# A change to a kernel

A Trainium2 kernel in raw Bass. Each change is traced through the code before it is run; then its result is given, and at the end why.

## The inputs

From the reference program:

~~~python
D_MODEL = 1024
BATCH = 1
SEQ = 256
DEPTH = 2
PLE_DIM = 256
EPS = 1e-6
N_ATTN_HEADS = 8
N_BUCKETS = 32
MAX_DISTANCE = 128
SC_WIDTH = D_MODEL // 2
CONV_WIDTH = 3
SWA_HEADS = N_ATTN_HEADS
SWA_KV_HEADS = 2
SWA_HEAD_DIM = (D_MODEL // 2) // SWA_HEADS
SWA_WINDOW = 128
SWA_BLOCK = 128
SWA_Q_WIDTH = SWA_HEADS * SWA_HEAD_DIM
SWA_KV_WIDTH = SWA_KV_HEADS * SWA_HEAD_DIM
D_IN_EVEN = 3 * SC_WIDTH + SWA_Q_WIDTH + 2 * SWA_KV_WIDTH
MOBA_HEADS = N_ATTN_HEADS
MOBA_HEAD_DIM = D_MODEL // MOBA_HEADS
MOBA_BLOCK = 256
MOBA_TOPK = 3
MOBA_Q_CHUNK = 32
D_FF = ((8 * D_MODEL // 3 + 127) // 128) * 128
N_EXPERTS = 8
TOP_K = 2
D_FF_EXPERT = 7 * D_MODEL // 2
N_EVEN = (DEPTH + 1) // 2
N_ODD = DEPTH // 2
kernel_name = "hybrid_conv_swa_moba_moe_trunk"
_drawn_inputs = setup_inputs
def setup_inputs(seed: int = 0) -> dict:
    key = jax.random.key(seed)
    ks = iter(jax.random.split(key, 40))
    f32 = jnp.float32
    def dense(shape, fan_in):
        return jax.random.normal(next(ks), shape, f32) * (fan_in ** -0.5)
    def gain(shape):
        return 1.0 + 0.05 * jax.random.normal(next(ks), shape, f32)
    return {
        "x": jax.random.normal(next(ks), (BATCH, SEQ, D_MODEL), f32),
        "p": jax.random.normal(next(ks), (DEPTH, BATCH, SEQ, PLE_DIM), f32),
        "rel_bias": 0.5 * jax.random.normal(next(ks), (N_BUCKETS, N_ATTN_HEADS), f32),
        "final_norm": gain((D_MODEL,)),
        "e_norm_mix": gain((N_EVEN, D_MODEL)),
        "e_w_in": dense((N_EVEN, D_MODEL, D_IN_EVEN), D_MODEL),
        "e_conv_w": dense((N_EVEN, CONV_WIDTH, SC_WIDTH), CONV_WIDTH),
        "e_sinks": 0.5 * jax.random.normal(next(ks), (N_EVEN, SWA_HEADS), f32),
        "e_w_out": dense((N_EVEN, SC_WIDTH + SWA_Q_WIDTH, D_MODEL), SC_WIDTH + SWA_Q_WIDTH),
        "e_norm_ffn": gain((N_EVEN, D_MODEL)),
        "e_ffn_gate": dense((N_EVEN, D_MODEL, D_FF), D_MODEL),
        "e_ffn_up": dense((N_EVEN, D_MODEL, D_FF), D_MODEL),
        "e_ffn_down": dense((N_EVEN, D_FF, D_MODEL), D_FF),
        "e_norm_ple": gain((N_EVEN, D_MODEL)),
        "e_ple_gate": dense((N_EVEN, D_MODEL, D_MODEL), D_MODEL),
        "e_ple_proj": dense((N_EVEN, PLE_DIM, D_MODEL), PLE_DIM),
        "o_norm_mix": gain((N_ODD, D_MODEL)),
        "o_w_qkv": dense((N_ODD, D_MODEL, 3 * D_MODEL), D_MODEL),
        "o_w_o": dense((N_ODD, D_MODEL, D_MODEL), D_MODEL),
        "o_norm_ffn": gain((N_ODD, D_MODEL)),
        "o_router": dense((N_ODD, D_MODEL, N_EXPERTS), D_MODEL),
        "o_exp_gate": dense((N_ODD, N_EXPERTS, D_MODEL, D_FF_EXPERT), D_MODEL),
        "o_exp_up": dense((N_ODD, N_EXPERTS, D_MODEL, D_FF_EXPERT), D_MODEL),
        "o_exp_down": dense((N_ODD, N_EXPERTS, D_FF_EXPERT, D_MODEL), D_FF_EXPERT),
        "o_norm_ple": gain((N_ODD, D_MODEL)),
        "o_ple_gate": dense((N_ODD, D_MODEL, D_MODEL), D_MODEL),
        "o_ple_proj": dense((N_ODD, PLE_DIM, D_MODEL), PLE_DIM),
    }
def setup_inputs(seed=0):
    import zlib
    import numpy as np
    out = dict(_drawn_inputs(seed))
    spreads = {}
    factors = {'e_sinks': 4.742, 'o_norm_ple': 66.872, 'e_norm_ple': 3.262, 'o_norm_mix': 2.96}
    for name, (base, spread) in spreads.items():
        noise = np.random.default_rng([zlib.crc32(name.encode()), seed]).standard_normal(out[name].shape)
        drawn = base * np.exp(spread * noise) if base else spread * noise
        out[name] = jnp.asarray(drawn.astype(out[name].dtype))
    for name, factor in factors.items():
        out[name] = (out[name] * factor).astype(out[name].dtype)
    return out
~~~

## The kernel

This version passes the check below. Parts that the changes do not touch are left out, as marked.

~~~python
from contextlib import ExitStack
import numpy as np
import concourse.bass as bass
from concourse import mybir
F32 = mybir.dt.float32
F32R = mybir.dt.float32r
I32 = mybir.dt.int32
U32 = mybir.dt.uint32
ALU = mybir.AluOpType
ACT = mybir.ActivationFunctionType
AX = mybir.AxisListType.X
P = 128
SEQ, D, HEADS, BUCKETS, PLE = 256, 1024, 8, 32, 256
TT = SEQ // P
KC = D // P
# ... lines 16 to 20 left out
SWA_D, SWA_KV, SWA_WINDOW = 64, 2, 128
# ... lines 22 to 31 left out
Q0_T, KV_T, CONV_T = 0, 2, 3
OUT0_T = 9
# ... lines 34 to 42 left out
C_IDENT, C_TRI, C_IOTA, C_ONES = 0, P, 2 * P, 3 * P
C_BEFORE = 4 * P
C_EIDX = C_BEFORE + EXPERTS * EXPERTS
# ... lines 46 to 62 left out
    for layer, reach in ((0, SWA_WINDOW), (1, SEQ)):
# ... lines 64 to 68 left out
def trunk(nc, x, p, rel_bias, final_norm, e_norm_mix, e_w_in, e_conv_w, e_sinks, e_w_out,
# ... lines 70 to 77 left out
    with ExitStack() as ctx:
        def sb(name, shape, dt=F32):
            return ctx.enter_context(nc.sbuf_tensor(name, shape, dt))
        def sem(name):
            return ctx.enter_context(nc.semaphore(name))
# ... lines 83 to 89 left out
        m_hi = sb("m_hi", [P, KC, SEQ], F32R)
# ... lines 91 to 112 left out
        work = sb("work", [P, 6 * D])
        gain_rows = work[0:6, 0:D]
        rdiag = score[:, 0, 0:SEQ]
        hg = work[:, 4 * D:6 * D].rearrange("p (t n) -> p t n", t=TT)
        gated_up = work[:, 2 * HALF:3 * HALF]
        proj1 = bias[:, 0:6].rearrange("p h m -> p (h m)")[:, 0:2 * D].rearrange("p (b n) -> p b n", b=4)
        oh = work[0:BUCKETS + 1, 4224:4992]
        taps = work[0:3 * SC // P, 4992:5120]
# ... lines 121 to 127 stand in the diff
        conv_a = work[:, 3712:4224].rearrange("p (j t) -> p j t", j=2)
        q1T = work[:, 0:2 * D].rearrange("p (j t) -> p j t", j=HEADS)
        k1T = work[:, 2 * D:4 * D].rearrange("p (j t) -> p j t", j=HEADS)
        v1 = work[:, 4 * D:6 * D].rearrange("p (t n) -> p t n", t=TT)
        silu = work[:, 0:HALF]
        hid = work[:, HALF:2 * HALF]
        hid_sb = hid
        sig = work[:, 2 * D:4 * D].rearrange("p (b n) -> p b n", b=4)
        xg_sb = work[:, D:2 * D]
        zero_rows = work[:, 4 * D:5 * D]
        y_of = [[xn[:, 0], xn[:, 1]], [work[:, D:2 * D], work[:, 5 * D:6 * D]]]
        y_sb = work[:, 2 * D:3 * D]
        pick = work[:, 3 * D:3 * D + 2 * P].rearrange("p (t s) -> p t s", t=TT)
        pick_g = work[:, 3 * D + 2 * P:3 * D + 4 * P].rearrange("p (t s) -> p t s", t=TT)
        place = work[:, 3 * D + 4 * P:3 * D + 6 * P]
        route = work[:, 4 * D:5 * D]
        logitT = work[0:2 * EXPERTS, 5 * D:5 * D + SEQ]
        ffn_silu = work[:, 0:D].rearrange("p (t n) -> p t n", t=TT)
        ffn_hid = work[:, D:2 * D].rearrange("p (t n) -> p t n", t=TT)
        ffn_hi = [m_hi[:, 4 * i:4 * i + 4] for i in range(2)]
        ffn_lo = [m_lo[:, 4 * i:4 * i + 4] for i in range(2)]
        hidT_hi = m_hi[:, 0:2].rearrange("p a (b s) -> p (a b) s", b=2)
        hidT_lo = m_lo[:, 0:2].rearrange("p a (b s) -> p (a b) s", b=2)
        tail_hi = m_hi[:, 2:4].rearrange("p a (b s) -> p (a b) s", b=2)
# ... lines 152 to 158 left out
        ident = cst[:, C_IDENT:C_IDENT + P]
        iota = cst[:, C_IOTA:C_IOTA + P]
        E = EXPERTS
# ... lines 162 to 177 left out
        before = cst[:, C_BEFORE:C_EIDX].rearrange("p (e f) -> p e f", e=E)
# ... lines 179 to 187 left out
        bank = [ctx.enter_context(nc.psum_tensor(f"bank{i}", [P, HALF], F32)) for i in range(8)]
        tile_loaded = [sem(f"tile_loaded{i}") for i in range(RAW)]
        hi_made, lo_made, tile_used = sem("hi_made"), sem("lo_made"), sem("tile_used")
# ... lines 191 to 195 left out
        rrow_ready, rrow_made, rows_scaled = sem("rrow_ready"), sem("rrow_made"), sem("rows_scaled")
        diag_ready, diag_copied = sem("diag_ready"), sem("diag_copied")
        diag_stored = sem("diag_stored")
        bias_loaded = [sem("bias_loaded0"), sem("bias_loaded1")]
        taps_ready, taps_made = sem("taps_ready"), sem("taps_made")
        pT_ready, p_hi_made, p_lo_made = sem("pT_ready"), sem("p_hi_made"), sem("p_lo_made")
        r_weighted, r_hi_made, r_lo_made = sem("r_weighted"), sem("r_hi_made"), sem("r_lo_made")
        memsets_done = sem("memsets_done")
# ... lines 204 to 209 stand in the diff
        scores_ready, negmax_ready, exp_made = sem("scores_ready"), sem("negmax_ready"), sem("exp_made")
        probs_ready, probT_ready, probT_made = sem("probs_ready"), sem("probT_ready"), sem("probT_made")
        oT_ready, oT_hi_made, oT_lo_made = sem("oT_ready"), sem("oT_hi_made"), sem("oT_lo_made")
        silu_made, hid_made = sem("silu_made"), sem("hid_made")
        hid_turned, hid_hi_made, hid_lo_made = sem("hid_turned"), sem("hid_hi_made"), sem("hid_lo_made")
        gated_made = sem("gated_made")
        sig_made, proj_made = sem("sig_made"), sem("proj_made")
        logitT_ready, logitT_made = sem("logitT_ready"), sem("logitT_made")
# ... lines 218 to 244 left out
        def by_group(tile, regrouped):
            if regrouped:
                v = tile.rearrange("p (k j g d) -> p g k j d", k=4, j=4, g=SWA_KV)
            else:
                v = tile.rearrange("p (k g j d) -> p g k j d", k=4, g=SWA_KV, j=4)
            return [v[:, g] for g in range(SWA_KV)]
        def head_out(layer, hd, dst):
            if layer == 0:
                lanes = slice(SWA_D * (hd % 2), SWA_D * (hd % 2) + SWA_D)
                return dst[lanes, 4 + hd // 2, :], bank[7][lanes, 0:SEQ]
            return dst[:, hd, :], bank[7][:, 0:SEQ]
# ... lines 256 to 259 left out
        BANKS = [2 * t + half for half, t in QUARTERS]
        TURN_BANKS = {0: (4, 5, 6, 7), 1: (4, 5, 6, 7), 2: (4, 6, 5, 7), 3: (4, 6, 5, 7), 4: (4, 5, 6, 7), 5: (0, 1, 2, 3)}
        def wait_sum(eng, done, b, n):
            eng.wait_ge(*((tile_used, n + 1) if b == 3 else (sum_ready, 3 * done + BANKS.index(b) + 1)))
        @block.sync
        def _(sp):
# ... lines 266 to 280 left out
            load(KV_T, cols_of(w_in, 4 * SC, 2 * P))
            for i in range(2):
                for part, first in enumerate((SC, 2 * SC, 0)):
                    load(CONV_T + 3 * i + part, cols_of(w_in, first + i * 2 * P, 2 * P))
            for i in range(4):
                load(OUT0_T + i, rows_of(e_w_out[0], i))
# ... lines 287 to 348 left out
            for q in (2, 0, 3, 1):
                (half, t), cols = QUARTERS[q], slice(q // 2 * HALF, (q // 2 + 1) * HALF)
# ... lines 351 to 354 left out
        def _(pool):
# ... lines 356 to 378 left out
            def sum_experts(*pairs):
                for n in (4, 2, 1):
                    for src, dst in pairs:
                        lead = (slice(None),) * (len(src.shape) - 1)
                        to = src[lead + (slice(0, n),)] if n > 1 else dst
                        ins = pool.tensor_tensor(to, src[lead + (slice(0, n),)], src[lead + (slice(n, 2 * n),)], ALU.add)
                    link(ins)
            def rank_experts():
                link(pool.tensor_tensor(over_pairs, before, over.unsqueeze(1).broadcast_to((P, E, E)), ALU.mult))
# ... lines 388 to 458 left out
        def _(act):
# ... lines 460 to 463 left out
            def split(n, slot=None, rounds=None):
# ... lines 465 to 467 left out
                act.activation(w_hi[:, slot % SPLIT], raw[:, slot], ACT.Copy).then_inc(hi_made, 1)
            def load_table(use, function):
                act.activation(table_probe[:, use:use + 1], cst[0:1, 0:1], function)
            def step(n, slot=None, rounds=None):
                act.wait_ge(tile_used, n + 1)
                split(n + SPLIT if slot is None else None, None if slot is None else (slot + SPLIT) % RAW, rounds)
            def square(i, q):
                half, t = QUARTERS[q] if i else (q % 2, q // 2)
                act.wait_ge(*((h_ready, 4 * (i - 1) + q + 1) if i else (x_loaded[t], 16)))
                at = slice(half * HALF, (half + 1) * HALF)
                act.activation(xn[:, t, at], h[:, t, at], ACT.Square, scale=(2 * D) ** -0.5,
                               accum_out=ssq[:, half, t:t + 1]).then_inc(squares_made, 1)
            def highs(i, half):
                for g in range(2 * half, 2 * half + 2):
                    act.wait_ge(xT_ready, 4 * i + g + 1)
                    if i == 4:
                        act.activation(x_hi[:, 2 * g:2 * g + 2, :], bank[TURN_BANKS[i][g]][:, :].rearrange("p (k t) -> p k t", k=2),
                                       ACT.Copy).then_inc(x_hi_made, 2)
                        continue
                    for k in range(2 * g, 2 * g + 2):
                        act.activation(x_hi[:, k, :], bank[TURN_BANKS[i][g]][:, (k % 2) * SEQ:(k % 2 + 1) * SEQ], ACT.Copy,
                                       scale=gainT[:, k, i:i + 1]).then_inc(x_hi_made, 1)
            def norm(i, between):
                if i == 0:
                    for q in range(4):
                        square(i, q)
                    for l in range(2):
                        act.wait_ge(diag_ready, l + 1)
                        act.activation(diag[:, l * DIAGS:(l + 1) * DIAGS], bank[2 + l][0:HEADS, 0:DIAGS], ACT.Copy).then_inc(diag_copied, 1)
# ... lines 497 to 499 left out
                    highs(i, 1)
                    return
                for half in range(2):
                    highs(i, half)
                    square(i, 2 * half)
                    square(i, 2 * half + 1)
                    if half == 0 and i != 4:
                        between()
# ... lines 508 to 514 stand in the diff
                    s, st = score[:, a % 2], stat[:, a % 2]
                    act.wait_ge(negmax_ready, a + 1)
                    act.activation(s[:, 0:P], s[:, 0:P], ACT.Exp, bias=st[:, 1, 0:1], accum_out=st[:, 2, 0:1])
                    if layer == 0:
                        act.activation(st[:, 3, :], st[:, 1, :], ACT.Exp, bias=sink[:, hd:hd + 1])
                    act.activation(s[:, P:DIAGS], s[:, P:DIAGS], ACT.Exp, bias=st[:, 1, 1:2],
                                   accum_out=st[:, 2, 1:2]).then_inc(exp_made, 1)
                def output(hd):
                    act.wait_ge(oT_ready, first + hd + 1)
                    dst, src = head_out(layer, hd, m_hi)
                    act.activation(dst, src, ACT.Copy).then_inc(oT_hi_made, 1)
                if layer == 1:
                    lead()
                exponentials(0)
                exponentials(1)
                if layer == 0:
                    lead()
                for hd in range(HEADS):
                    extra(hd)
                    if layer == 1 and hd % 2 and hd + 1 < HEADS:
                        exponentials(hd + 1)
                    if hd:
                        output(hd - 1)
                    act.wait_ge(probT_ready, first + hd + 1)
# ... lines 539 to 544 stand in the diff
            def split_q(n):
                act.wait_ge(tile_loaded[n], 16)
                for dst, src in zip(by_group(w_hi[:, n], True), by_group(raw[:, n], False)):
                    ins = act.activation(dst, src, ACT.Copy)
                ins.then_inc(hi_made, 1)
            norm(0, lambda: split_q(0))
            split_q(1)
            split(KV_T)
            step(Q0_T)
            act.wait_ge(tile_used, Q0_T + 2)
            for j in range(4):
                act.activation(q0T[:, j], bank[j][:, 0:SEQ], ACT.Copy).then_inc(q0_made, 1)
# ... lines 557 to 589 stand in the diff
            def fstep(n):
                step(n, n % RAW, (n + SPLIT) // RAW)
            def ffn_block(b, n, cols=HALF, ups=2):
                count = TT * b
                for i in range(ups):
                    fstep(n + i)
                if count == 0:
                    act.wait_ge(rstd_made, 2)
                for t in range(TT):
# ... lines 599 to 603 left out
            def ffn_turned(b, parity, banks, cols=HALF):
                for t in range(TT):
                    act.wait_ge(hid_turned, TT * b + t + 1)
                    act.activation(ffn_hi[parity][:, 0:cols // P, t * P:(t + 1) * P],
                                   bank[banks[t]][:, 0:cols].rearrange("p (c t) -> p c t", t=P), ACT.Copy).then_inc(hid_hi_made, 1)
# ... lines 609 to 639 left out
            norm(2, lambda: step(PLE0_T - 1))
# ... lines 641 to 643 left out
            for i in range(3):
                step(PLE0_T + i)
            load_table(1, ACT.Sigmoid)
            sigmoids(2, PLE0_T + 4)
            norm(3, lambda: step(PLE0_T + 3))
            load_table(2, ACT.Exp)
            split(PLE0_T + 4 + SPLIT)
            def qkv_tile(i):
                act.wait_ge(tile_used, QKV_T + i + 1)
# ... lines 653 to 655 left out
                pair, part = i // 3, i % 3
                if part == 1:
                    act.activation(q1T[:, 2 * pair:2 * pair + 2], bank[i % 4][:, :].rearrange("p (j t) -> p j t", j=2),
                                   ACT.Copy).then_inc(q1_made, 1)
                if part == 2:
                    for t in range(TT):
                        act.activation(v1[:, t, pair * 2 * P:(pair + 1) * 2 * P], bank[i % 4][:, t * SEQ:(t + 1) * SEQ], ACT.Copy,
                                       scale=rstd[:, t:t + 1]).then_inc(v1_made, 1)
                split(QKV_T + i + SPLIT)
            def beside1(hd):
                for i in qkv_beside(hd):
                    qkv_tile(i)
                if hd >= HEADS - 2:
                    step(OUT1_T + hd - HEADS + 2)
# ... lines 670 to 672 left out
            attention(1, lambda: qkv_tile(2), beside1)
            step(OUT1_T + 2)
            norm(4, None)
            act.wait_ge(logitT_ready, 1)
            act.activation(logitT, bank[0][0:2 * EXPERTS, 0:SEQ], ACT.Copy).then_inc(logitT_made, 1)
            act.wait_ge(rstd_made, 5)
            for t in range(TT):
                act.activation(xn[:, t], h[:, t], ACT.Copy, scale=rstd[:, t:t + 1]).then_inc(rows_scaled, 1)
# ... lines 681 to 684 left out
            step(OUT1_T + 3)
            load_table(3, ACT.Silu)
            def projected(b):
                act.wait_ge(*((tile_used, PROJ1_T + 1) if b == 3 else (proj_ready, b + 1)))
                act.activation(proj1[:, b], bank[b][:, :], ACT.Copy).then_inc(proj_made, 1)
            def gathered_first(half):
                act.wait_ge(gather_ready, half + 1)
                for c in range(4):
                    act.activation(x_hi[:, 4 * half + c, 0:P], bank[4 + half][:, c * P:(c + 1) * P], ACT.Copy,
                                   scale=gainT[:, 4 * half + c, 4:5]).then_inc(xg_hi_made, 1)
            def gathered(j):
                for half in range(2):
                    act.wait_ge(gather_ready, 2 * j + (half + 1))
                    for k in range(4 * half, 4 * half + 4):
                        ins = act.activation(x_hi[:, k, 0:P], bank[4 + half][:, k % 4 * P:(k % 4 + 1) * P], ACT.Copy,
                                             scale=gainT[:, k, 4:5])
                    ins.then_inc(xg_hi_made, 1)
            def st(k, j=None, b=None):
# ... lines 703 to 706 left out
                step(at(k, j, b), n % RAW, r if b is None else r + b)
            def silu_of():
                act.activation(silu, bank[0][:, :], ACT.Silu).then_inc(e_silu_made, 1)
            def hidT_of(hid, tile=hidT_hi):
                act.wait_ge(hidT_ready, hid)
                act.activation(tile, bank[2][:, :].rearrange("p (c t) -> p c t", c=4), ACT.Copy).then_inc(hidT_hi_made, 1)
            def y_half(j, half, used):
                act.wait_ge(*((tile_used, used + 1) if half else (y_ready, j + 1)))
                act.activation(y_sb[:, half * HALF:(half + 1) * HALF], bank[6 + half][:, :], ACT.Copy).then_inc(y_made, 1)
# ... lines 716 to 737 left out
            step(PROJ1_T)
# ... lines 739 to 756 left out
            act.activation(place, bank[3][:, 0:2 * P], ACT.Copy).then_inc(place_made, 1)
# ... lines 758 to 765 left out
            norm(5, lambda: step(n - 1, (GATE1_T - 1) % RAW, (GATE1_T - 1 + SPLIT) // RAW + (JOB_TILES // RAW) * nj))
            step(n, GATE1_T % RAW, (GATE1_T + SPLIT) // RAW + (JOB_TILES // RAW) * nj)
# ... lines 768 to 771 left out
            for half, t in QUARTERS[:2]:
                cols = slice(half * HALF, (half + 1) * HALF)
                act.activation(xn[:, t, cols], hg[:, t, cols], ACT.Copy, scale=rstd[:, t:t + 1]).then_inc(early_out, 1)
        PASSES = ((1, 0), (0, 1), (0, 0))
        @block.tensor
        def _(pe):
            def three(dst, stat_hl, mov_hl, start, stop, tick=None):
                for i, (a, b) in enumerate(PASSES):
                    mm = pe.matmul(dst, stat_hl[a], mov_hl[b], start=start and i == 0, stop=stop and i == 2)
                if tick is not None:
                    mm.then_inc(tick, 1)
            def w_tile(slot, n):
                return [w[:, slot % SPLIT].rearrange("p (c n) -> p c n", n=n) for w in (w_hi, w_lo)]
            def both(pair, *at):
                return [t[at] for t in pair]
            XHL, MHL = (x_hi, x_lo), (m_hi, m_lo)
            ALL = slice(None)
# ... lines 789 to 794 left out
            def up_tile(n, b, slot=None, norm=None, between=None):
                wait_tile(n)
                w = w_tile(n if slot is None else slot, 2 * P)
                def part(f, ks, start):
                    for k in ks:
                        dst = bank[b][:, f * SEQ:(f + 1) * SEQ]
                        for i, (s, m) in enumerate(PASSES):
                            mm = pe.matmul(dst, both(w, ALL, k, slice(f * P, (f + 1) * P))[s], both(XHL, ALL, k)[m],
                                           start=start and (k, i) == (0, 0), stop=(k, i) == (KC - 1, 2), skip_group_check=True)
                    if (f, ks[-1]) == (1, KC - 1):
                        mm.then_inc(tile_used, 1)
                if norm is None:
                    for f in range(2):
                        part(f, range(KC), True)
# ... lines 809 to 826 left out
                turn_x(norm, 1)
                with_low(range(KC // 2))
                with_high(range(KC // 2, KC))
                with_low(range(KC // 2, KC)).then_inc(tile_used, 1)
            def token_tile(n, b, first, cols, tick):
                w = w_tile(n, 2 * P)
                for t in range(TT):
                    for k in range(KC):
                        three(bank[b][:, t * cols:(t + 1) * cols], both(XHL, ALL, k, slice(t * P, (t + 1) * P)),
                              both(w, ALL, k, slice(first, first + cols)), k == 0, k == KC - 1,
                              tick if (t, k) == (TT - 1, KC - 1) else None)
            def down_tile(n, a, c0, b0, start, stop, slot=None, last=False, chunks=(0, 1), before=None, banks=BANKS):
                wait_tile(n)
                w = w_tile(n if slot is None else slot, D)
                for pos, b in enumerate(banks):
                    t, half = b // 2, b % 2
                    if before is not None and pos in before:
                        before[pos]()
                    for kk in chunks:
                        three(bank[b0 + b][:, :], both(a, ALL, c0 + kk, slice(t * P, (t + 1) * P)),
                              both(w, ALL, kk, slice(half * HALF, (half + 1) * HALF)),
                              start and kk == 0, stop and kk == 1,
                              None if kk == 0 else tile_used if b == 3 else sum_ready if last else None)
            def turn_x(i, half):
                for g in range(2 * half, 2 * half + 2):
                    pe.wait_ge(*((h_ready, 4 * (i - 1) + 2 * half + 2) if i else (xn_ready, 2 * half + 2)))
                    for k in range(2 * g, 2 * g + 2):
                        for t in range(TT):
                            at = k % 2 * SEQ + t * P
                            mm = pe.transpose(bank[TURN_BANKS[i][g]][:, at:at + P], (h if i else xn)[:, t, k * P:(k + 1) * P], ident)
                    mm.then_inc(xT_ready, 1)
# ... lines 858 to 861 left out
            def attention(layer, qT_of, kT_of, v_of, lead, extra, out_tile):
# ... lines 863 to 868 left out
                        pe.wait_ge(q1_made, hd // 2 + 1)
                        pe.wait_ge(k1_made, hd // 2 + 1)
                    q, k = qT_of(hd), kT_of(hd)
                    pe.matmul(b[:, 0:P], q[:, 0:P], k[:, 0:P], start=True, stop=True)
                    pe.matmul(b[:, P:DIAGS], q[:, P:SEQ], k, start=True, stop=True).then_inc(scores_ready, 1)
                def output(hd):
                    a = layer * HEADS + hd
                    if layer == 1:
                        pe.wait_ge(v1_made, 2 * (hd // 2) + 2)
# ... lines 878 to 884 stand in the diff
                    pe.matmul(o[:, P:SEQ], v[1], pT[:, 2 * P:DIAGS], start=False, stop=True).then_inc(oT_ready, 1)
                if layer == 1:
                    lead()
                scores(0)
                scores(1)
                if layer == 0:
                    lead()
                for hd in range(HEADS):
                    a = layer * HEADS + hd
                    extra(hd)
# ... lines 895 to 899 left out
                    for c in range(3):
                        mm = pe.transpose(bank[6][:, c * P:(c + 1) * P], score[:, a % 2, c * P:(c + 1) * P], ident)
# ... lines 902 to 904 left out
                if layer == 0:
                    out_tile(3, (0,), BANKS[:2])
                    output(HEADS - 1)
                    out_tile(3, (0,), BANKS[2:])
                else:
                    out_tile(2)
                    output(HEADS - 1)
                    out_tile(3, (0,))
                out_tile(3, (1,))
# ... lines 914 to 925 left out
            turn_x(0, 0)
            turn_x(0, 1)
            pe.wait_ge(gainT_made, 1)
            for i in range(2):
                w = w_tile(Q0_T + i, HALF)
                wait_high(Q0_T + i)
                for part, (s, x) in enumerate(((0, x_hi), (1, x_hi), (0, x_lo))):
                    if part == 1:
                        wait_tile(Q0_T + i)
                    for j in range(4):
                        if j == 2:
                            pe.wait_ge(diag_copied, 2)
                        for k in range(4):
                            if part == 0 and j == 0:
                                pe.wait_ge(x_hi_made, 4 * i + k + 1)
                            if part == 2 and j == 0:
                                wait_chunks(0, 4 * i + k)
                            mm = pe.matmul(bank[j][:, 0:SEQ], w[s][:, k, j * P:(j + 1) * P], x[:, 4 * i + k],
                                           start=(i, part, k) == (0, 0, 0), stop=(i, part, k) == (1, 2, 3))
                mm.then_inc(tile_used, 1)
            wait_tile(KV_T)
# ... lines 947 to 962 stand in the diff
                elif hd < 6:
                    out_tile(hd - 4)
                else:
                    out_tile(2, (hd % 2,))
            def conv_tile(n):
                if n == 1:
                    pe.wait_ge(taps_made, 1)
                if n == 4:
                    pe.wait_ge(c_made, 1)
                if n == 5:
                    pe.wait_ge(conv_made, 1)
                up_tile(CONV_T + n, n % 4)
            pe.wait_ge(q0_made, 4)
            pe.wait_ge(aux_loaded, 80)
            pe.transpose(bank[1][:, 0:12], taps, cst[0:12, C_IDENT:C_IDENT + 12]).then_inc(taps_ready, 1)
            for l in range(2):
                for c in range(2):
                    for t in range(TT):
# ... lines 981 to 991 stand in the diff
                    w = w_tile(n + part, cols)
                    if norm is not None and part == 0:
                        for t in range(TT):
                            if t:
                                turn_x(norm, 1)
                            for kk in c:
                                pe.wait_ge(x_hi_made, KC * norm + kk + 1)
                                for m in (1, 0):
# ... lines 1000 to 1006 left out
                        mm.then_inc(tile_used, 1)
                        continue
                    for t in range(TT):
                        for kk in range(len(c)):
                            if norm is not None and t == 0:
                                wait_chunks(norm, c[kk])
                            three(bank[first + t][:, 0:cols], both(XHL, ALL, c[kk], slice(t * P, (t + 1) * P)), both(w, ALL, kk),
                                  (part, kk) == (0, 0), (part, kk) == (len(ks) - 1, len(c) - 1),
                                  tile_used if (t, kk) == (1, len(c) - 1) else None)
            HALVES = (range(4), range(4, KC))
            def ffn_turn(b, banks, cols=HALF):
                for t in range(TT):
                    pe.wait_ge(hid_made, TT * b + t + 1)
                    for c in range(cols // P):
                        mm = pe.transpose(bank[banks[t]][:, c * P:(c + 1) * P], ffn_hid[:, t, c * P:(c + 1) * P], ident)
                    mm.then_inc(hid_turned, 1)
            def ffn_down(n, parity, c, first=False, last=False):
                wait_tile(n)
                w = w_tile(n, D)
                for b in BANKS:
# ... lines 1027 to 1032 left out
                    if b == 3:
                        mm.then_inc(tile_used, 1)
                    elif last:
# ... lines 1036 to 1064 left out
            def gate_by_bank(n, at):
                for g in range(2):
                    wait_tile(n + g)
                for b in BANKS:
                    t, half = b // 2, b % 2
                    for g in range(2):
                        w = w_tile(at + g, D)
                        for kk in range(2):
                            three(bank[4 + b][:, :], both(XHL, ALL, 4 + 2 * g + kk, slice(t * P, (t + 1) * P)),
                                  both(w, ALL, kk, slice(half * HALF, (half + 1) * HALF)), False, (g, kk) == (1, 1),
                                  None if kk == 0 else tile_used if b == 3 else sum_ready if g == 1 else None)
            def gate(i, n, at):
                if i == 2:
                    wait_chunks(i, KC - 1)
                    for g in range(4):
                        down_tile(n + g, XHL, 2 * g, 4, g == 0, g == 3, at + g, last=g == 3)
# ... lines 1081 to 1084 left out
                for pos, b in enumerate(BANKS):
                    t, half = b // 2, b % 2
                    if pos == 2:
                        turn_x(i, 1)
# ... lines 1089 to 1098 left out
                mm.then_inc(tile_used, 1)
                wait_chunks(i, KC - 1)
                down_tile(n + 1, XHL, 2, 4, False, False, at + 1)
                gate_by_bank(n + 2, at + 2)
            down_tile(PLE0_T, (p_hi[:, 0], p_lo[:, 0]), 0, 0, True, True, before={0: lambda: turn_x(2, 0), 2: lambda: turn_x(2, 1)})
            gate(2, PLE0_T + 1, PLE0_T + 1)
            turn_x(3, 0)
            def qkv_tile(i):
# ... lines 1107 to 1112 left out
                else:
                    wait_tile(QKV_T + i)
                    token_tile(QKV_T + i, i % 4, 0, 2 * P, tile_used)
            def out_tile(i, chunks=(0, 1)):
# ... lines 1117 to 1120 left out
                pe.wait_ge(oT_lo_made, HEADS + 2 * i + 1 + chunks[-1])
                down_tile(OUT1_T + i, MHL, 2 * i, 0, i == 0, i == 3, last=i == 3, chunks=chunks,
                          before={3: lambda: turn_x(4, 0)} if (i, chunks) == (3, (1,)) else None)
            def beside1(hd):
                for i in qkv_beside(hd):
                    qkv_tile(i)
                if hd >= HEADS - 2:
                    out_tile(hd - HEADS + 2)
            qkv_tile(0)
            qkv_tile(1)
            attention(1, lambda hd: q1T[:, hd], lambda hd: k1T[:, hd],
                      lambda hd: [v1[:, t, hd * P:(hd + 1) * P] for t in range(TT)],
                      lambda: qkv_tile(2), beside1, out_tile)
# ... lines 1134 to 1141 left out
            turn_x(4, 1)
# ... lines 1143 to 1149 left out
            def proj(kk, banks):
                wait_tile(PROJ1_T)
                w = w_tile(PROJ1_T, D)
                for b in banks:
                    t, half = b // 2, b % 2
                    three(bank[b][:, :], (p_hi[:, 1, kk, t * P:(t + 1) * P], p_lo[:, 1, kk, t * P:(t + 1) * P]),
                          both(w, ALL, kk, slice(half * HALF, (half + 1) * HALF)), kk == 0, kk == 1,
                          (tile_used if b == 3 else proj_ready) if kk == 1 else None)
# ... lines 1158 to 1175 left out
            def turn_rows(j):
                pe.wait_ge(xg_loaded, 16 * j)
                for c in range(KC):
                    mm = pe.transpose(bank[4 + c // 4][:, (c % 4) * P:(c % 4 + 1) * P], xg_sb[:, c * P:(c + 1) * P], ident)
                    if c % 4 == 3:
                        mm.then_inc(gather_ready, 1)
            def scatter(j):
                pe.wait_ge(place_made, 1)
                for q, (half, t) in enumerate(QUARTERS):
                    if t == 0:
                        pe.wait_ge(y_made, 2 * j + (half + 1))
                    if q == 3:
                        turn_x(5, 0)
                    pe.matmul(bank[4 + 2 * t + half][:, :], place[:, t * P:(t + 1) * P], y_sb[:, half * HALF:(half + 1) * HALF],
                              start=True, stop=True).then_inc(scatter_ready, 1)
            def turn(hid):
                pe.wait_ge(e_hid_made, hid)
                for c in range(4):
                    mm = pe.transpose(bank[2][:, c * P:(c + 1) * P], hid_sb[:, c * P:(c + 1) * P], ident)
                mm.then_inc(hidT_ready, 1)
            def gate_up(k, j=None, b=None, rows=None, hid=None):
                for i in range(4):
# ... lines 1198 to 1213 left out
                    mm.then_inc(tile_used, 1)
            def down(k, j, b, hid, start=False, stop=False, parts=(0, 1), hidT=(hidT_hi, hidT_lo)):
                pe.wait_ge(hidT_hi_made, hid)
                for i in parts:
# ... lines 1218 to 1228 left out
                    if not (stop and i):
# ... lines 1230 to 1233 left out
                        product(1, 0, 1).then_inc(tile_used, 1)
                    else:
                        wait_tile(at(k + i, j, b))
                        for half in range(2):
                            product(half, 1, 0)
                            product(half, 0, 1, end=True).then_inc(tile_used if half else y_ready, 1)
# ... lines 1240 to 1265 left out
            for t in range(TT):
                mm = pe.transpose(bank[3][:, t * P:(t + 1) * P], pick_g[:, t], ident)
# ... lines 1268 to 1276 left out
        def _(ve):
# ... lines 1278 to 1301 left out
            def rstd_diag():
                for t in range(TT):
                    ve.tensor_scalar(rdiag[:, t * P:(t + 1) * P], ident, rstd[:, t:t + 1], None, ALU.mult).then_inc(rdiag_made, 1)
# ... lines 1305 to 1315 left out
            def last_norm():
                rsqrt(6)
                for half, t in QUARTERS[2:]:
                    at = slice(half * HALF, (half + 1) * HALF)
# ... lines 1320 to 1325 left out
            def attention(layer, scale, lead, extra):
                first = layer * HEADS
                def maxima(hd):
# ... lines 1329 to 1333 left out
                    parts = ((slice(0, DIAGS), scale),) if layer == 0 else \
                        ((slice(0, P), scale[:, 0:1]), (slice(P, DIAGS), scale[:, 1:2]))
# ... lines 1336 to 1346 left out
                def output(hd):
                    ve.wait_ge(oT_hi_made, first + hd + 1)
                    dst, src = head_out(layer, hd, m_lo)
                    ve.tensor_tensor(dst, src, head_out(layer, hd, m_hi)[0], ALU.subtract).then_inc(oT_lo_made, 1)
                if layer == 1:
                    lead()
# ... lines 1353 to 1359 left out
                    ve.tensor_scalar(s[:, 0:P], s[:, 0:P], st[:, 4, 0:1], None, ALU.mult)
                    ve.tensor_scalar(s[:, P:DIAGS], s[:, P:DIAGS], st[:, 4, 1:2], None, ALU.mult).then_inc(probs_ready, 1)
                maxima(0)
                maxima(1)
                if layer == 0:
                    probabilities(0)
                    lead()
                for hd in range(HEADS):
                    if layer == 1:
# ... lines 1369 to 1381 stand in the diff
            for t in range(TT):
                ve.wait_ge(x_loaded[t], 16)
            def split_q(n):
                ve.wait_ge(hi_made, n + 1)
                for dst, src, hi in zip(by_group(w_lo[:, n], True), by_group(raw[:, n], False), by_group(w_hi[:, n], True)):
                    ins = ve.tensor_tensor(dst, src, hi, ALU.subtract)
                ins.then_inc(lo_made, 1)
            rsqrt(0)
            for half, t in QUARTERS:
                cols = slice(half * HALF, (half + 1) * HALF)
# ... lines 1392 to 1399 left out
            split(KV_T)
# ... lines 1401 to 1414 left out
            def beside(hd):
                if hd < 4:
                    conv_tile(hd + 2)
                elif hd < 6:
                    split(OUT0_T + hd - 4 + SPLIT)
            def conv_tile(n):
                i, part = n // 3, n % 3
                ve.wait_ge(tile_used, CONV_T + n + 1)
                ps = bank[n % 4][:, :].rearrange("p (j t) -> p j t", j=2)
                if part == 1:
                    ve.wait_ge(c_made, i + 1)
                    link(ve.tensor_tensor(cu[:, 2 * i:2 * i + 2, 2:SEQ + 2], c_sb, ps, ALU.mult))
                    for tap in range(3):
                        for j in range(2):
                            src, w = cu[:, 2 * i + j, tap:tap + SEQ], conv_w[:, 4 * tap + 2 * i + j:4 * tap + 2 * i + j + 1]
                            if tap == 0:
                                ins = ve.tensor_scalar(conv_y[:, j], src, w, None, ALU.mult)
                            else:
                                ins = ve.scalar_tensor_tensor(out=conv_y[:, j], in0=src, scalar=w, in1=conv_y[:, j],
                                                              op0=ALU.mult, op1=ALU.add)
                        link(ins)
                if part == 2:
                    ve.tensor_tensor(conv_a, conv_y, ps, ALU.mult).then_inc(conv_made, 1)
                    ve.wait_ge(conv_hi_made, i + 1)
                    ve.tensor_tensor(m_lo[:, 2 * i:2 * i + 2], conv_a, m_hi[:, 2 * i:2 * i + 2], ALU.subtract)\
                        .then_inc(conv_lo_made, 1)
                split(CONV_T + n + SPLIT)
            conv_tile(0)
            attention(0, SWA_D ** -0.5, lambda: conv_tile(1), beside)
            add_banks(0, 0, OUT0_T + 3)
            lows(1, (0,))
            split(OUT0_T + 2 + SPLIT)
            lows(1, (1,))
            rsqrt(1)
            split(OUT0_T + 3 + SPLIT)
            def fsplit(n):
                split(n + SPLIT)
            def ffn_hidden(b, n, cols=HALF):
                ve.wait_ge(tile_used, n + 1)
# ... lines 1454 to 1459 left out
            def ffn_low(b, parity, banks, cols=HALF):
                for t in range(TT):
                    ve.wait_ge(hid_hi_made, TT * b + t + 1)
                    at = (slice(None), slice(0, cols // P), slice(t * P, (t + 1) * P))
                    ve.tensor_tensor(ffn_lo[parity][at], bank[banks[t]][:, 0:cols].rearrange("p (c t) -> p c t", t=P),
# ... lines 1465 to 1497 left out
            def embed(l, proj):
                for q, (half, t) in enumerate(QUARTERS):
# ... lines 1500 to 1505 left out
                    if l == 1:
                        ve.wait_ge(h_ready, 4 * 5 + q + 1)
                        cols = slice(half * HALF, (half + 1) * HALF)
# ... lines 1509 to 1522 left out
            def scale_k(i):
                pair, part = i // 3, i % 3
                if part == 0:
                    ve.wait_ge(tile_used, QKV_T + i + 1)
# ... lines 1527 to 1538 left out
            attention(1, q_scale, lambda: scale_k(2), beside1)
# ... lines 1540 to 1553 left out
            ve.tensor_tensor(tmp2, tmp2, before.unsqueeze(1).broadcast_to((P, TT, E, E)), ALU.mult).then_inc(tied, 1)
# ... lines 1555 to 1613 left out
            def hidden_of(b, j=None, k=0):
                count = b if j is None else BLOCKS * j + b
                ve.wait_ge(tile_used, at(k + 2, j, b))
# ... lines 1617 to 1683 left out
~~~

## The check

Each version is built for the chip and then run in the instruction-level simulator with its race detector on. The run must end, and the outputs must be finite and agree with the reference within bounds. A version can fail by a data race, a semaphore race, a deadlock, NaN or inf, wrong values, a read of memory that it has not written, or a refusal by the build. The simulator fills memory that was never written with NaN and refuses most reads of bytes that still belong to an earlier tile.

## Change 1, to the kernel above

~~~diff
--- before.py
+++ after.py
@@ -121,7 +121,8 @@
         p_raw = work[:, 5 * D:6 * D].rearrange("p (l t n) -> p l t n", l=2, t=TT)
         q0T = work[:, 0:D].rearrange("p (j t) -> p j t", j=4)
         k0T = work[:, D:D + SEQ]
-        v0 = work[:, D + SEQ:D + 2 * SEQ].rearrange("p (t n) -> p t n", t=TT)
+        v0T = work[:, 4224:4224 + SEQ]
+        v0 = work[:, 4480:4480 + 2 * SEQ].rearrange("p (t g r d) -> p t g r d", t=TT, g=SWA_KV, r=2)
         c_sb = work[:, 1536:2048].rearrange("p (j t) -> p j t", j=2)
         cu = work[:, 2048:2048 + 4 * (SEQ + 2)].rearrange("p (j t) -> p j t", j=4)
         conv_y = work[:, 3200:3712].rearrange("p (j t) -> p j t", j=2)
@@ -204,6 +205,7 @@
         h_ready, squares_made, xn_ready = sem("h_ready"), sem("squares_made"), sem("xn_ready")
         xT_ready, x_hi_made, x_lo_made = sem("xT_ready"), sem("x_hi_made"), sem("x_lo_made")
         vec_step = sem("vec_step")
+        vT_ready, v0_made = sem("vT_ready"), sem("v0_made")
         q0_made, kv0_made, c_made, b_made = sem("q0_made"), sem("kv0_made"), sem("c_made"), sem("b_made")
         conv_hi_made, conv_lo_made, conv_made = sem("conv_hi_made"), sem("conv_lo_made"), sem("conv_made")
         q1_made, k1_made, v1_made = sem("q1_made"), sem("k1_made"), sem("v1_made")
@@ -508,7 +510,7 @@
             def row_of_rstd(use):
                 act.wait_ge(rrow_ready, use)
                 act.activation(rrow[:, :], bank[7][:, 0:SEQ], ACT.Copy).then_inc(rrow_made, 1)
-            def attention(layer, lead, extra):
+            def attention(layer, lead, extra, late=lambda hd: None):
                 first = layer * HEADS
                 def exponentials(hd):
                     a = first + hd
@@ -539,6 +541,7 @@
                     if hd == 0:
                         act.wait_ge(diag_stored, 16)
                     act.activation(probT[:, hd % 2], bank[6][:, 0:DIAGS], ACT.Copy).then_inc(probT_made, 1)
+                    late(hd)
                     if hd + 2 < HEADS and (layer == 0 or hd % 2):
                         exponentials(hd + 2)
                 output(HEADS - 1)
@@ -557,33 +560,45 @@
             split(Q0_T + 1 + SPLIT)
             act.wait_ge(tile_used, KV_T + 1)
             act.activation(k0T, bank[4][:, 0:SEQ], ACT.Copy).then_inc(kv0_made, 1)
-            act.activation(v0, bank[5][:, 0:SEQ].rearrange("p (t n) -> p t n", t=TT), ACT.Copy).then_inc(kv0_made, 1)
+            act.activation(v0T, bank[4][:, SEQ:2 * SEQ], ACT.Copy).then_inc(kv0_made, 1)
             split(KV_T + SPLIT)
             act.wait_ge(taps_ready, 1)
             act.activation(conv_w[:, :], bank[1][:, 0:12], ACT.Copy).then_inc(taps_made, 1)
             for l in range(2):
                 act.wait_ge(pT_ready, l + 1)
                 act.activation(p_hi[:, l], bank[6 + l][:, :].rearrange("p (c t) -> p c t", c=2), ACT.Copy).then_inc(p_hi_made, 1)
+            act.wait_ge(vT_ready, 1)
+            for r in range(2):
+                act.activation(v0[:, :, :, r].rearrange("p t g d -> p (t g) d"),
+                               bank[5][:, 0:SEQ].rearrange("p (u d) -> p u d", d=SWA_D), ACT.Copy).then_inc(v0_made, 1)
             act.wait_ge(r_weighted, 1)
             act.activation(r_hi, r_raw[:, :, :], ACT.Copy).then_inc(r_hi_made, 1)
-            def beside(hd):
-                if hd < 4:
-                    conv_tile(hd + 2)
-                elif hd < 6:
-                    step(OUT0_T + hd - 4)
-            def conv_tile(n):
+            def conv_copy(n):
                 act.wait_ge(tile_used, CONV_T + n + 1)
                 i, part = n // 3, n % 3
                 if part == 0:
                     if i:
                         act.wait_ge(conv_made, 1)
                     act.activation(c_sb, bank[(3 * i) % 4][:, :].rearrange("p (j t) -> p j t", j=2), ACT.Copy).then_inc(c_made, 1)
+            def conv_rest(n):
+                i, part = n // 3, n % 3
                 if part == 2:
                     act.wait_ge(conv_made, i + 1)
                     act.activation(m_hi[:, 2 * i:2 * i + 2], conv_a, ACT.Copy).then_inc(conv_hi_made, 1)
                 split(CONV_T + n + SPLIT)
+            def conv_tile(n):
+                conv_copy(n)
+                conv_rest(n)
+            def beside(hd):
+                if hd < 4:
+                    conv_copy(hd + 2)
+            def beside_late(hd):
+                if hd < 4:
+                    conv_rest(hd + 2)
+                elif hd < 6:
+                    step(OUT0_T + hd - 4)
             conv_tile(0)
-            attention(0, lambda: conv_tile(1), beside)
+            attention(0, lambda: conv_tile(1), beside, beside_late)
             step(OUT0_T + 2)
             load_table(0, ACT.Silu)
             norm(1, lambda: step(OUT0_T + 3))
@@ -878,7 +893,7 @@
                     pe.wait_ge(probT_made, a + 1)
                     if hd:
                         pe.wait_ge(oT_lo_made, a)
-                    o = head_out(layer, hd, m_hi)[1]
+                    o = bank[7][:, 0:SEQ]
                     v, pT = v_of(hd), probT[:, hd % 2]
                     pe.matmul(o[:, 0:P], v[0], pT[:, 0:P], start=True, stop=True)
                     pe.matmul(o[:, P:SEQ], v[0], pT[:, P:2 * P], start=True, stop=False)
@@ -947,16 +962,19 @@
             w = w_tile(KV_T, 2 * P)
             for k in range(KC):
                 three(bank[4][:, 0:SEQ], both(w, ALL, k, slice(0, P)), both(XHL, ALL, k), k == 0, k == KC - 1)
-            token_tile(KV_T, 5, P, P, tile_used)
+            for k in range(KC):
+                three(bank[4][:, SEQ:2 * SEQ], both(w, ALL, k, slice(P, 2 * P)), both(XHL, ALL, k), k == 0, k == KC - 1,
+                      tile_used if k == KC - 1 else None)
             def group(hd):
                 return slice(SWA_D * (hd // 4), SWA_D * (hd // 4) + SWA_D)
             def out_tile(i, chunks=(0, 1), banks=BANKS):
-                if i == 0:
-                    pe.wait_ge(conv_lo_made, 2)
-                if i >= 2:
+                if i < 2:
+                    pe.wait_ge(conv_lo_made, i + 1)
+                else:
                     pe.wait_ge(oT_lo_made, 4 * i - 6 + 2 * chunks[-1])
-                down_tile(OUT0_T + i, MHL, 2 * i, 0, i == 0, i == 3, last=i == 3, chunks=chunks,
-                          before={3: lambda: turn_x(1, 0)} if (i, chunks) == (3, (1,)) else None, banks=banks)
+                ahead = {2: lambda: pe.wait_ge(conv_made, 2)} if i == 0 else \
+                    {3: lambda: turn_x(1, 0)} if (i, chunks) == (3, (1,)) else None
+                down_tile(OUT0_T + i, MHL, 2 * i, 0, i == 0, i == 3, last=i == 3, chunks=chunks, before=ahead, banks=banks)
             def beside(hd):
                 if hd < 4:
                     conv_tile(hd + 2)
@@ -981,11 +999,16 @@
                         mm = pe.transpose(bank[6 + l][:, c * SEQ + t * P:c * SEQ + (t + 1) * P],
                                           p_raw[:, l, t, c * P:(c + 1) * P], ident)
                 mm.then_inc(pT_ready, 1)
+            pe.wait_ge(kv0_made, 2)
+            for t in range(TT):
+                mm = pe.transpose(bank[5][:, t * P:(t + 1) * P], v0T[:, t * P:(t + 1) * P], ident)
+            mm.then_inc(vT_ready, 1)
             conv_tile(0)
-            pe.wait_ge(kv0_made, 2)
+            pe.wait_ge(v0_made, 2)
             pe.wait_ge(p_lo_made, 2)
             attention(0, lambda hd: q0T[group(hd), hd % 4], lambda hd: k0T[group(hd)],
-                      lambda hd: [v0[:, t, group(hd)] for t in range(TT)], lambda: conv_tile(1), beside, out_tile)
+                      lambda hd: [v0[:, t, hd // 4].rearrange("p r d -> p (r d)") for t in range(TT)],
+                      lambda: conv_tile(1), beside, out_tile)
             def gate_up_pair(n, first, ks, cols, norm=None):
                 for part, c in enumerate(ks):
                     wait_tile(n + part)
@@ -1369,13 +1392,15 @@
                         probabilities(hd)
                         if hd % 2 and hd + 1 < HEADS:
                             maxima(hd + 1)
-                    extra(hd)
+                        extra(hd)
                     if layer == 0 and hd + 1 < HEADS:
                         probabilities(hd + 1)
                     if hd:
                         output(hd - 1)
                     if hd + 2 < HEADS and (layer == 0 or hd % 2):
                         maxima(hd + 2)
+                    if layer == 0:
+                        extra(hd)
                 output(HEADS - 1)
             ve.memset(zeros_r[:, :].bitcast(F32), 0.0).then_inc(memsets_done, 1)
             ve.memset(cu[:, :, 0:2], 0.0).then_inc(memsets_done, 1)
~~~

### Trace

1. The diff in order.
 - Views: `v0T` is work[:, 4224:4480]. `v0` is work[:, 4480:4992], shaped t, g, r, d. The old v0 columns 1280:1536 become idle.
 - Semaphores: `vT_ready` and `v0_made` are new.
 - ACT attention: gains `late(hd)` after the probT copy.
 - ACT setup: copies v0T from bank 4, then v0 twice from bank 5. conv_tile splits into `conv_copy` (early) and `conv_rest` (late).
 - PE output: writes all of bank[7][:, 0:SEQ].
 - PE KV tile: V transposed goes to bank 4 columns 256:512. Two transposes go to bank 5.
 - PE out_tile: waits `conv_lo_made` i+1 for i<2. For i=0, `conv_made` 2 is awaited at position 2.
 - PE attention: waits `v0_made` 2, and the stationary operand is the doubled v0.
 - DVE attention: for layer 0, `extra(hd)` moves from the front of the iteration to its end.

2. Do the new views overlap live data? `oh` is rows 0..32 of 4224:4992, exactly under v0T and v0. PE reads it for the two diag products, and ACT waits `diag_ready, l + 1` for l = 0 and 1 in norm(0), long before the v0T copy. `taps` starts at 4992, where v0 ends (4480 + 512). p_raw starts at 5120 and conv_a ends at 4224. No clash among the printed views.

3. KV tile. K fills bank 4 columns 0:256, then V starts a second group in 256:512. Its start clears written bits over the whole bank, but K's group has finished and its data stays, as the Trainium skill's PSUM page states (bits are cleared, not data). tile_used rises once, on V's last matmul, so ACT reads bank 4 after both. The result is V transposed, 128 dims by 256 tokens, matching v0T.

4. V back to tokens. PE waits `kv0_made, 2` and transposes two blocks into bank 5; ACT waits `vT_ready, 1`. Source "p (u d)" with u=4 is (t, g), and the destination t stride of 256 equals two g strides of 128, so "(t g)" merges. Both r copies are written, and PE waits `v0_made, 2` before attention. ACT reaches that copy after pT_ready, which PE has already raised; PE's conv_tile(0) between needs only the split of tile 3. No cycle here.

5. Head output. `v0[:, t, hd // 4]` as (r d) is 128 contiguous columns, so bank 7 gets the head's 64 rows in both halves. head_out then reads lanes 0:64 or 64:128 by hd % 2, and either half holds the same head. Values hold, and bank 7's next write waits `oT_lo_made, a`.

6. Can the two halves of ACT's conv work block? At hd=0, ACT does conv_copy(2), probT(0), then conv_rest(2), which waits conv_made 1. DVE reaches conv_tile(2) after probabilities(1), needing exp_made 2 (issued before the loop), and maxima(2), needing scores(2) from PE. PE needs nothing from late(0) for that in the printed lines. DVE then waits conv_hi_made 1, which ACT supplies. At hd=3 the same pattern holds with conv_made 2: probabilities(4) needs exponentials(4), issued at the end of ACT's hd=2. Splits line up too: SPLIT acts as 3 here (step(Q0_T) splits tile 3), so tile 8, for conv 5, is split at hd=0, and tile 9, for out_tile(0), at hd=1. No cycle appears, though PE's lines 895 to 899 and 902 to 904 are left out.

7. Now the bank reuse by out_tile(0), PE's extra at hd=4. It writes banks 0 to 3 in BANKS order. `q // 2 * HALF` beside `QUARTERS[q]` gives half = q//2, so BANKS is [0, 2, 1, 3]. Last users: bank 0 is conv tile 4, read by DVE in `link(ve.tensor_tensor(cu[...], c_sb, ps, ALU.mult))`; bank 2 is conv tile 2; bank 1 is conv tile 5; bank 3 is conv tile 3, read by ACT. Bank 2 is covered by conv_lo_made 1, since conv tile 2's product precedes it. Banks 1 and 3 come at positions 2 and 3, behind `conv_made, 2`; DVE reached that after waiting c_made 2, so ACT's bank 3 read is covered.

8. What covers bank 0 at position 0? The waits before it are conv_lo_made 1 (DVE conv_tile(2), hd=0) and the split of tile 9 (DVE conv_tile(3), end of hd=1). DVE reads bank 0 in conv_tile(4), now the end of its hd=2 iteration: probabilities(3), output(1), maxima(4), conv_tile(4).

9. Does PE's attention chain supply the order? Before hd=4, PE needs for head 3's transposes probabilities(3), the start of DVE's hd=2. Output(2) waits `oT_lo_made, 2`, which is DVE output(1), still ahead of conv_tile(4). Scores(5) reuses a buffer that maxima(3) freed at hd=1, if the unseen wait is of that kind. PE's conv_tile(5) waits conv_made 1 and tile 8, both hd=0. ACT's probT_made 3 carries nothing from DVE's conv_tile(4): ACT conv_rest(4) only splits tile 10. So none of the printed waits orders the read of bank 0 before out_tile(0)'s first matmul.

10. Before the change, `conv_lo_made, 2` stood in front of the whole of out_tile(0) and came after conv_tile(4) on DVE. Its loosening drops that edge for bank 0. The accesses are a TensorE write and a VectorE read of the same bank and quadrants, which the PSUM page says the hardware does not arbitrate.

11. Remaining places. out_tile(0) reads chunks 0 and 1 of m_hi and m_lo, made by conv half 0, so conv_lo_made 1 is right for the operands. out_tile(1) waits conv_lo_made 2 for chunks 2 and 3. Conv tile 4 into bank 0 waits c_made 1; conv tile 5 into bank 1 waits conv_made 1, after conv tile 1's read. conv_y and conv_a keep their order on DVE.

12. Weighing: layout, values and progress hold as printed. The one fault is PE's bank 0 write in out_tile(0) at position 0, unordered with DVE's conv_tile(4) read. A slow DVE may be needed for them to collide, but a detector that goes by ordering should report it. An unseen wait in PE's attention loop is the main way out. The forecast is a data race on bank 0.

Verdict before the run: it fails with a data race (chance of passing: 25 in 100).

### Result

The version failed with a data race.

~~~text
PsumBankConflict: PSUM bank conflict (core 0): PE WRITE(bank0) and the earlier DVE READ(bank0) both use PSUM bank 0, partitions 0-31, and nothing orders them: the earlier instruction is DVE instruction #90 and engine PE is only synchronized with DVE instructions through #85.
Prior Instruction I-6020 : DVE TensorTensor wait:S[c_made]>=2 out=[dt.float32@work_set+2566:[[6144, 128], [258, 2], [1, 256]]] in=[dt.float32@work_set+1536:[[6144, 128], [1, 512]], dt.float32@bank0_set:[[512, 128], [1, 512]]] op=AluOpType.mult  update:S[vec_step]++1
Current Instruction I-2475 :  PE Matmult wait:S[lo_made]>=10 out=[dt.float32@bank0_set:[[512, 128], [1, 512]]] in=[dt.float32r@w_hi_set:[[6144, 128], [1, 512]], dt.float32r@m_lo_set:[[2048, 128], [1, 128]]] start_tensor_calc=True stop_tensor_calc=False tile_size=(128, 128) tile_position=(0, 0) 
~~~

## Trying a fix

Steps 8 to 10 found this fault: I-2475 is the first matmul of `out_tile(0)`, whose `lo_made` >= 10 is tile 9's split; I-6020, DVE #90 with `c_made` >= 2, is `conv_tile(4)`'s bank 0 read. PE is ordered only through #85. The next split, `lo_made` 11, follows that read.

~~~diff
--- before.py
+++ after.py
@@ -973,5 +973,5 @@
                 else:
                     pe.wait_ge(oT_lo_made, 4 * i - 6 + 2 * chunks[-1])
-                ahead = {2: lambda: pe.wait_ge(conv_made, 2)} if i == 0 else \
+                ahead = {0: lambda: pe.wait_ge(lo_made, OUT0_T + 2), 2: lambda: pe.wait_ge(conv_made, 2)} if i == 0 else \
                     {3: lambda: turn_x(1, 0)} if (i, chunks) == (3, (1,)) else None
                 down_tile(OUT0_T + i, MHL, 2 * i, 0, i == 0, i == 3, last=i == 3, chunks=chunks, before=ahead, banks=banks)
~~~

`conv_tile(4)` on DVE ends with the split of tile 10, which should raise `lo_made` to 11 after the bank 0 read. PE now waits for 11 before it writes bank 0. The split needs ACT's `conv_rest(4)` and tile 7 used, both before PE's hd 4, so no cycle shows. Banks 1 and 3 keep `conv_made` 2. The left-out body of DVE's `split` and a fault hidden so far are the remaining risks. Chance of passing: 86 in 100.

The patched version passed the check.

The run confirms that a wait for `lo_made` 11 orders the bank 0 read before the write; the patched version was not run on a chip. It cures the fault, and it asks for slightly more than the fault needs, since PE also waits for conv tile 4's tap products and tile 10's split. That split's body is left out. "both before PE's hd 4" is inexact: `conv_rest(4)` needs nothing of PE's hd 4, but nothing printed orders it before.

## Why change 1 failed

The deciding rule is in the Trainium skill's PSUM page and the message: a TensorE write and a VectorE read of one bank and quadrant need an order. The hardware does not arbitrate, so a chip would be harmed whenever the two overlap; how often they would was not measured.

Before the change, `conv_lo_made` 2 stood in front of the whole tile. DVE's `extra(2)` also preceded probabilities(3), for which PE's head 3 transposes must wait, in lines that are left out.

The trace in hindsight. The forecast was right, and by the real cause. Steps 7 to 9 decided it: bank 0 at position 0, last read by DVE in conv_tile(4), with printed waits that reach no further than DVE's output(1), which stands ahead of conv_tile(4).

Step 9 left open an unseen wait for the scores buffer, and step 12 left one in PE's attention loop open. The message settles that for bank 0. The patched version, which differs only in one added wait, bears out steps 2 to 6 and 11 in the simulator.

To carry over. When a change loosens or delays a wait that stood before writes to PSUM banks, or moves an access of those banks later, list each bank's last accesses by other engines and check that some wait ahead of that bank's own first write covers them; ready operands do not show that the destination bank is free.
